# A change to a kernel

A Trainium2 kernel in Tile. Each change is traced through the code before it is run; then its result is given, and at the end why.

## The inputs

From the reference program:

~~~python
D_MODEL = 1024
BATCH = 1
SEQ = 1024
DEPTH = 1
GRID_W = 64
CTX_LEN = 256
EPS = 1e-6
N_MOD = 9
D_FF = 2816
HEAD_DIM = 64
N_Q_HEADS = 8
N_KV_HEADS = 2
GROUP = N_Q_HEADS // N_KV_HEADS
ATT_WIDTH = N_Q_HEADS * HEAD_DIM
KV_WIDTH = N_KV_HEADS * HEAD_DIM
Q_BLOCK = 128
ROPE_THETA = 10000.0
ROPE_PAIRS = HEAD_DIM // 4
ATT_SCALE = HEAD_DIM ** -0.5
HG_HEADS = 4
HG_DK = 128
HG_DV = 128
HG_WIDTH = HG_HEADS * HG_DK
HG_VWIDTH = HG_HEADS * HG_DV
HG_SCALE = HG_DK ** -0.5
CHUNK = 64
IN_SPLITS = (ATT_WIDTH, KV_WIDTH, KV_WIDTH, HG_WIDTH, HG_VWIDTH, HG_WIDTH, HG_WIDTH, HG_VWIDTH, D_MODEL, D_MODEL)
D_IN = sum(IN_SPLITS)
kernel_name = "hybrid_gqa_hgrn2_macaron_prefix_block"
_drawn_inputs = setup_inputs
def setup_inputs(seed: int = 0) -> dict:
    key = jax.random.key(seed)
    ks = jax.random.split(key, 20)
    nrm = lambda k, shape, s: jax.random.normal(k, shape, jnp.float32) * s
    gain = lambda k, shape: 1.0 + 0.02 * jax.random.normal(k, shape, jnp.float32)
    return {
        "x": nrm(ks[0], (BATCH, SEQ, D_MODEL), 1.0),
        "c": nrm(ks[1], (BATCH, D_MODEL), 1.0),
        "ctx": nrm(ks[2], (BATCH, CTX_LEN, D_MODEL), 1.0),
        "c_ctx": nrm(ks[3], (D_MODEL,), 1.0),
        "w_mod": nrm(ks[4], (DEPTH, D_MODEL, N_MOD * D_MODEL), 0.5 * D_MODEL ** -0.5),
        "b_mod": nrm(ks[5], (DEPTH, N_MOD * D_MODEL), 0.02),
        "norm_pre": gain(ks[6], (DEPTH, 3, D_MODEL)),
        "norm_post": gain(ks[7], (DEPTH, 3, D_MODEL)),
        "ffn_w_gate": nrm(ks[8], (DEPTH, 2, D_MODEL, D_FF), D_MODEL ** -0.5),
        "ffn_w_up": nrm(ks[9], (DEPTH, 2, D_MODEL, D_FF), D_MODEL ** -0.5),
        "ffn_w_down": nrm(ks[10], (DEPTH, 2, D_FF, D_MODEL), D_FF ** -0.5),
        "w_in": nrm(ks[11], (DEPTH, D_MODEL, D_IN), D_MODEL ** -0.5),
        "q_norm": gain(ks[12], (DEPTH, HEAD_DIM)),
        "k_norm": gain(ks[13], (DEPTH, HEAD_DIM)),
        "hg_lower_bound": nrm(ks[14], (2, DEPTH + 1, HG_WIDTH), 0.1),
        "hg_norm": gain(ks[15], (DEPTH, HG_DV)),
        "w_att_out": nrm(ks[16], (DEPTH, ATT_WIDTH, D_MODEL), ATT_WIDTH ** -0.5),
        "w_hg_out": nrm(ks[17], (DEPTH, HG_VWIDTH, D_MODEL), HG_VWIDTH ** -0.5),
        "w_o": nrm(ks[18], (DEPTH, D_MODEL, D_MODEL), D_MODEL ** -0.5),
    }
def setup_inputs(seed=0):
    import zlib
    import numpy as np
    out = dict(_drawn_inputs(seed))
    spreads = {}
    factors = {'ctx': 4.752,
     'norm_pre': 5.996,
     'norm_post': 7.37,
     'q_norm': 8.0,
     'k_norm': 8.0,
     'hg_lower_bound': 8.0,
     'hg_norm': 8.0}
    for name, (base, spread) in spreads.items():
        noise = np.random.default_rng([zlib.crc32(name.encode()), seed]).standard_normal(out[name].shape)
        drawn = base * np.exp(spread * noise) if base else spread * noise
        out[name] = __import__('jax').numpy.asarray(drawn.astype(out[name].dtype))
    for name, factor in factors.items():
        out[name] = (out[name] * factor).astype(out[name].dtype)
    return out
~~~

## The kernel

This version passes the check below. Parts that the changes do not touch are left out, as marked.

~~~python
from contextlib import ExitStack
import concourse.bass as bass
import concourse.tile as tile
from concourse import mybir
from concourse.masks import make_identity
from concourse._compat import with_exitstack
F32 = mybir.dt.float32
R = mybir.dt.float32r
U8 = mybir.dt.uint8
I32 = mybir.dt.int32
BF16 = mybir.dt.bfloat16
AF = mybir.ActivationFunctionType
ALU = mybir.AluOpType
AX = mybir.AxisListType
PSUM = bass.MemoryType.PSUM
DRAM = bass.MemoryType.DRAM
P = 128
D = 1024
KT = D // P
SEQ = 1024
NCTX = 256
T = SEQ + NCTX
DFF = 2816
NF = DFF // P
EPS = 1e-6
RSQRT_SEED = float(0x5F3759DF)
CHUNK = 64
NQH = 8
NKV = 2
HD = 64
NKT = T // P
KV_W = 128
HG_SCALE = 128 ** -0.5
ATT_SCALE = HD ** -0.5
HGH = 4
TOK_COLS = ((0, 256), (256, 512), (512, 768), (1280, 1536), (1536, 1792))
COL_COLS = ((768, 1280), (1792, 5376))
B_HQ, B_FF, B_FB, B_G, B_GA, B_GB = 0, 4, 8, 12, 16, 24
CH = ((0, 512), (512, 512), (1024, 256))
LAST = ((1, 256, 256),)
TAIL = 256
FULL = tuple((i, 0, n) for i, (_, n) in enumerate(CH))
def f32(ap):
    return ap.bitcast(F32)
@with_exitstack
def hybrid_block(ctx: ExitStack, tc: tile.TileContext, xT, cc, cols, w_mod, w_gate, w_up, w_down, w_tok, w_col,
# ... lines 47 to 49 left out
    const = ctx.enter_context(tc.tile_pool(name="const", bufs=1))
    up = ctx.enter_context(tc.tile_pool(name="u", bufs=1))
    stp = ctx.enter_context(tc.tile_pool(name="stage", bufs=3))
    dram = ctx.enter_context(tc.tile_pool(name="dram", bufs=1, space=DRAM))
    uc_ctx = ExitStack()
    ucp = uc_ctx.enter_context(tc.tile_pool(name="uc", bufs=1, side="right"))
    ident = const.tile([P, P], F32, name="ident")
    make_identity(nc, ident)
    ident_r = const.tile([P, P], R, name="ident_r")
    dve.tensor_copy(ident_r, ident)
    ones = const.tile([P, P], F32, name="ones")
    dve.memset(ones, 1.0)
    x1T = dram.tile([D, T], F32, name="x1T")
    x2T = dram.tile([D, SEQ], F32, name="x2T")
    q_d = dram.tile([SEQ, 512], F32, name="q_d")
    oatt_d = dram.tile([512, SEQ], F32, name="oatt_d")
    ohg_d = dram.tile([512, SEQ], F32, name="ohg_d")
    hq_d = dram.tile([512, SEQ], F32, name="hq_d")
    hg_d = dram.tile([512, SEQ], F32, name="hg_d")
    hv_d = dram.tile([T, 512], F32, name="hv_d")
    f_d = [dram.tile([512, T], F32, name=f"f{i}_d") for i in range(2)]
    gate_d = [dram.tile([D, SEQ], F32, name=f"gate{i}_d") for i in range(2)]
    uh = [(up if i < 2 else ucp).tile([P, KT, n], R, name=f"uh{i}") for i, (_, n) in enumerate(CH)]
    ul = [(up if i < 2 else ucp).tile([P, KT, n], R, name=f"ul{i}") for i, (_, n) in enumerate(CH)]
    def load_w(wp, src, a, eng=dve):
        st = stp.tile([P, 1024], F32, name="st")
        sp.dma_start(out=st, in_=src)
        hi = wp.tile([P, 1024], R, name="w")
        lo = wp.tile([P, 1024], R, name="w")
        act.copy(hi, st)
        eng.tensor_tensor(lo, st, f32(hi), op=ALU.subtract)
        return (hi.rearrange("p (a b) -> p a b", a=a), lo.rearrange("p (a b) -> p a b", a=a))
    def rows_p(ap):
        return ap.rearrange("(a p) b -> p a b", p=P)
    def term(ps, t, first, last):
        lh, ll, rh, rl = t
        pe.matmul(ps, lh, rh, start=first, stop=False)
        pe.matmul(ps, lh, rl, start=False, stop=False)
        pe.matmul(ps, ll, rh, start=False, stop=last)
    def mm3(ps, terms):
        for i, t in enumerate(terms):
            term(ps, t, i == 0, i == len(terms) - 1)
    def evac(k, dst, src):
        if k % 2:
            dve.tensor_copy(dst, src)
        else:
            act.copy(dst, src)
    col = const.tile([P, 137], F32, name="col")
# ... lines 98 to 100 left out
    lb = const.tile([P, 2, HGH], F32, name="lb")
    oml = const.tile([P, 2, HGH], F32, name="oml")
    le = const.tile([P, 2, 2, HGH], F32, name="le")
    mods = const.tile([P, 9, KT, 2], F32, name="mods")
    gpre = const.tile([P, 3, KT, 2], F32, name="gpre")
    gpost = const.tile([P, 3, KT, 2], F32, name="gpost")
    def lower_bounds(raw):
        sp.dma_start(out=raw, in_=cols[:, 121:137])
        lbr = raw.rearrange("p (a e h) -> p a e h", a=2, e=2)
        dve.tensor_tensor(lb, lbr[:, :, 0], lbr[:, :, 1], op=ALU.max)
        for e in range(2):
            dve.tensor_tensor(le[:, :, e], lbr[:, :, e], lb, op=ALU.subtract)
        act.activation(le, le, AF.Exp)
        dve.tensor_tensor(lb, le[:, :, 0], le[:, :, 1], op=ALU.add)
        dve.reciprocal(lb, lb)
        dve.tensor_tensor(lb, lb, le[:, :, 0], op=ALU.mult)
        dve.tensor_scalar(oml, lb, -1.0, 1.0, op0=ALU.mult, op1=ALU.add)
    def finish_mod(m, ds, ss):
        i, kind = divmod(m, 3)
        shape = [P, ds.stop - ds.start, ss.stop - ss.start]
        def wide(v):
            return v[:, ds].unsqueeze(2).broadcast_to(shape)
        md = mods[:, m, ds, ss]
        dve.tensor_tensor(md, md, wide(bias_c[:, m]), op=ALU.add)
        if kind == 1:
            dve.scalar_tensor_tensor(gpre[:, i, ds, ss], md, 1.0, wide(npre[:, i]), op0=ALU.add, op1=ALU.mult)
        elif kind == 2:
            dve.scalar_tensor_tensor(gpost[:, i, ds, ss], md, 1.0 if i == 1 else 0.5, wide(npost[:, i]),
                                     op0=ALU.mult, op1=ALU.mult)
    def dot(st, junk, row, out):
        dve.scalar_tensor_tensor(junk, st, 1.0, row, op0=ALU.mult, op1=ALU.mult, accum_out=out)
    def mod_first(d, s, st, split=False):
        for m in (1, 0):
            t = st()
            sp.dma_start(out=t, in_=w_mod[m * KT + d])
            to = mods[:, m, d, s:s + 1]
            if split and m == 0:
                pool.tensor_tensor(t, t, crow[s], op=ALU.mult)
                act.activation(t, t, AF.Copy, accum_out=to)
            else:
                dot(t, t, crow[s], to)
            finish_mod(m, slice(d, d + 1), slice(s, s + 1))
    def mod_stream(ms, junkp):
        halves = []
        def step(m, d):
            ss = range(2 if m < 5 else 1)
            st = stp.tile([P, D], F32, name="st")
            sp.dma_start(out=st, in_=w_mod[m * KT + d])
            if d == 0:
                halves[:] = [const.tile([P, 2, KT], F32, name="mh", bufs=2)]
# ... lines 151 to 155 left out
            if d == KT - 1:
                for s in ss:
                    dve.tensor_tensor(mods[:, m, :, s], mods[:, m, :, s], halves[0][:, s], op=ALU.add)
                finish_mod(m, slice(0, KT), slice(0, len(ss)))
        return [(lambda m=m, d=d: step(m, d)) for m in ms for d in range(KT)]
    def rsqrt(r, src, width):
        w = const.tile([P, 32], F32, name="nw", bufs=4)
        n = r.shape[-1]
        t, q = w[:, 0:n], w[:, 16:16 + n]
        dve.tensor_scalar(t, src, 1.0 / width, EPS, op0=ALU.mult, op1=ALU.add)
        ri = r.bitcast(I32)
        dve.tensor_scalar(ri, t.bitcast(I32), -0.5, RSQRT_SEED, op0=ALU.mult, op1=ALU.add)
        for _ in range(3):
            dve.scalar_tensor_tensor(q, r, -0.5, r, op0=ALU.mult, op1=ALU.mult)
            dve.tensor_tensor(q, q, t, op=ALU.mult)
            dve.scalar_tensor_tensor(r, q, 1.5, r, op0=ALU.add, op1=ALU.mult)
    class Norms:
        def __init__(self, tp, psp, nacc=2, nsq=2, nxt=3, ndg=2, dgw=256, dg='dg'):
            self.dg = dg
            self.tp, self.psp, self.bufs, self.dgw = tp, psp, dict(acc=nacc, sq=nsq, xt=nxt, dg=ndg), dgw
            self.todo = []
        def tile(self, name, n):
            return self.tp.tile([P, self.dgw if name == "dg" else 512], F32, name=name, bufs=self.bufs[name])[:, 0:n]
        def bank(self):
            return self.psp.tile([P, 512], F32, name="cb")
        def columns(self, accs, n, width):
            nt = n // P
            ps = self.bank()
            for g in range(nt):
                for j, acc in enumerate(accs):
                    pe.matmul(ps[:, g:g + 1], acc[:, g * P:(g + 1) * P], ones[:, 0:1], start=(j == 0),
                              stop=(j == len(accs) - 1))
            r = const.tile([P, 4], F32, name="rc", bufs=4)[:, 0:nt]
            rsqrt(r, ps[:, 0:nt], width)
            return r
        def diag(self, accs, n, width):
            r = self.columns(accs, n, width)
            dg = self.tile(self.dg, n)
            for g in range(n // P):
                dve.tensor_scalar(dg[:, g * P:(g + 1) * P], ident, r[:, g:g + 1], None, op0=ALU.mult)
            return dg
        def spread(self, dg, n):
            ps = self.bank()[:, 0:n]
            for g in range(n // P):
                pe.matmul(ps[:, g * P:(g + 1) * P], ones, dg[:, g * P:(g + 1) * P], start=True, stop=True)
            return ps
        def squares(self, y, c0, n, j, acc):
            yj = y[:, 2 * j:2 * j + 2, c0:c0 + n]
            sq = (acc if j == 0 else self.tile("sq", 2 * n)).rearrange("p (a b) -> p a b", a=2)
            act.activation(sq, yj, AF.Square)
            if j:
                a3 = acc.rearrange("p (a b) -> p a b", a=2)
                dve.tensor_tensor(a3, a3, sq, op=ALU.add)
        def chain(self, sub, y, post, src, dst, pre):
            i, c0, n = sub
# ... lines 211 to 213 left out
            def halves(acc):
                return [acc[:, 0:n], acc[:, n:2 * n]]
            acc = self.tile("acc", 2 * n)
# ... lines 217 to 222 left out
            acc = self.tile("acc", 2 * n) if pre is not None else None
            for j in range(nj):
                xt = self.tile("xt", 2 * n).rearrange("p (a b) -> p a b", a=2)
                sp.dma_start(out=xt, in_=rows_p(src[2 * j * P:(2 * j + 2) * P, o:o + n]))
                yj = y[:, 2 * j:2 * j + 2, c0:c0 + n]
                for e in range(2):
                    yd = yj[:, e]
                    dve.scalar_tensor_tensor(yd, yd, gpost[:, post, 2 * j + e, s:s + 1], r, op0=ALU.mult, op1=ALU.mult)
                pool.tensor_tensor(yj, yj, xt, op=ALU.add)
                if pre is not None:
                    self.squares(y, c0, n, j, acc)
            sp.dma_start(out=rows_p(dst[:, o:o + n]), in_=y[:, :, c0:c0 + n])
            if pre is not None:
# ... lines 236 to 240 left out
                for j in range(nj):
# ... lines 242 to 247 left out
                    act.copy(hj, yj)
                    pool.tensor_tensor(ul[i][:, 2 * j:2 * j + 2, c0:c0 + n], yj, f32(hj), op=ALU.subtract)
        def add(self, *args, **kw):
            g = self.chain(*args, **kw)
            self.todo.append([g, next(g), args[0][0]])
        def pump(self):
            for it in list(self.todo):
                it[1] -= 1
                if it[1] < 0:
                    try:
                        it[1] = next(it[0])
                    except StopIteration:
                        self.todo.remove(it)
        def drain(self, chunks=(0, 1, 2)):
            while any(it[2] in chunks for it in self.todo):
                self.pump()
    def ffn(which, chunks, heads, ends, ys, wp, hp, psA, psB, finish, start, pump, tasks=(), before=lambda sub: None):
# ... lines 265 to 267 left out
        def work():
            slots[1] += 1
            while slots[0] - len(tasks) < min(slots[0], slots[0] * slots[1] / slots[2]):
                tasks.pop(0)()
        def gu(ws, sub, k_outer=False, pump=None):
            i, c0, n = sub
            cs_ = slice(c0, c0 + n)
            acc = [[psA.tile([P, 512], F32, name="bank")[:, 0:n] for _ in range(2)] for _ in ws]
            if k_outer:
# ... lines 277 to 289 left out
            for pg, pu in acc:
                sl = hp.tile([P, 512], F32, name="sl", bufs=2)[:, 0:n]
                hh, hl = [hp.tile([P, 512], R, name="h")[:, 0:n] if i < 2 else hp.tile([P, 256], R, name="hc", bufs=4)
# ... lines 293 to 300 left out
        def down(ws, hs, sub, d, first, urgent=False):
            i, c0, n = sub
            py = psB.tile([P, 512], F32, name="y")[:, 0:n]
            mm3(py, [(w[0][:, d, :], w[1][:, d, :], h[0], h[1]) for w, h in zip(ws, hs)])
            yd = ys[i][:, d, c0:c0 + n]
            with tc.high_priority(None if urgent else 0):
                if first:
                    act.copy(yd, py)
                else:
                    dve.tensor_tensor(yd, py, yd, op=ALU.add)
        def gcol(wsrc, f):
            return load_w(wp, wsrc[which, f], KT)
        def row(f):
            return load_w(wp, w_down[which, f], KT)
        def block(b, todo):
            fs = (2 * b, 2 * b + 1)
            hs = {sub[0]: [] for sub in todo}
            for f in fs:
                w = (gcol(w_gate, f), gcol(w_up, f))
                for sub in todo:
                    hs[sub[0]] += gu([w], sub, pump=pump)
                    work()
            ws = [row(f) for f in fs]
            for d in range(0, KT, 2):
                for sub in todo:
# ... lines 326 to 330 left out
        def block_by_chunk(b, todo):
            fs = (2 * b, 2 * b + 1)
            gw = [(gcol(w_gate, f), gcol(w_up, f)) for f in fs]
            ws = []
            for j, sub in enumerate(todo):
# ... lines 336 to 339 left out
                hs = gu(gw, sub, k_outer=(b == 0), pump=pump)
                ws = ws or [row(f) for f in fs]
                if b == 0 and j + 1 < len(todo):
                    start(todo[j + 1][0])
# ... lines 344 to 362 left out
    w1 = w1_ctx.enter_context(tc.tile_pool(name="w1", bufs=10))
    np_ = n1_ctx.enter_context(tc.tile_pool(name="ffn1n", bufs=1, side="right"))
    psN = n1_ctx.enter_context(tc.tile_pool(name="ps1c", bufs=2, space=PSUM, side="right"))
    nrm = Norms(np_, psN, dg='sq')
    ys = [None] * 3
    for i, cm in ((1, n1_ctx), (0, y1_ctx), (2, y1_ctx)):
        yp = cm.enter_context(tc.tile_pool(name=f"ffn1y{i}", bufs=1, side="right"))
        ys[i] = yp.tile([P, KT, CH[i][1]], F32, name=f"y{i}")
    with f1_ctx:
        hp = f1_ctx.enter_context(tc.tile_pool(name="ffn1", bufs=8))
        psA = f1_ctx.enter_context(tc.tile_pool(name="ps1a", bufs=4, space=PSUM))
        psB = f1_ctx.enter_context(tc.tile_pool(name="ps1y", bufs=2, space=PSUM))
        def sl(n):
            return hp.tile([P, 512], F32, name="sl", bufs=2)[:, 0:n]
        crow = [hp.tile([P, D], F32, name=f"crow{s}", bufs=1) for s in range(2)]
        rows = {}
        def fetch(i):
            o, n = CH[i]
            for j in range(KT // 2):
                sp.dma_start(out=ys[i][:, 2 * j:2 * j + 2, :], in_=rows_p(xT[2 * j * P:(2 * j + 2) * P, o:o + n]))
        def row_norms(i):
            n = CH[i][1]
            acc = nrm.tile("acc", n)
            for d in range(KT):
                sq = acc if d == 0 else nrm.tile("sq", n)
                act.activation(sq, ys[i][:, d, :], AF.Square)
                if d:
                    dve.tensor_tensor(acc, acc, sq, op=ALU.add)
            ps = nrm.spread(nrm.diag([acc], n, D), n)
            rows[i] = nrm.tile("acc", n)
            act.copy(rows[i], ps)
        def build_u(i, before):
            o, n = CH[i]
            s = 1 if i == 2 else 0
            for d in range(KT):
                before(d)
                u32 = nrm.tile("xt", n) if i in (2,) else sl(n)
                h = uh[i][:, d, :]
                pool.tensor_tensor(u32, ys[i][:, d, :], rows[i], op=ALU.mult)
                act.activation(u32, u32, AF.Identity, bias=mods[:, 0, d, s:s + 1], scale=gpre[:, 0, d, s:s + 1])
                act.copy(h, u32)
                pool.tensor_tensor(ul[i][:, d, :], u32, f32(h), op=ALU.subtract)
        spare = ys[2].rearrange("p a b -> p (a b)").rearrange("p (t d) -> p t d", d=D)
        turn = [0]
        def stage():
            return stp.tile([P, D], F32, name="st")
        def next_spare():
            turn[0] += 1
            return spare[:, turn[0] % 2] if turn[0] % 3 else stage()
# ... lines 412 to 415 left out
                def before(d):
                    mod_first(d, 0, next_spare)
                    if d == 4:
                        fetch(1)
                    if d == 7:
                        row_norms(1)
# ... lines 422 to 426 left out
                def before(d):
                    if d == 4:
                        row_norms(2)
                    mod_first(d, 1, stage)
# ... lines 431 to 433 left out
        sp.dma_start(out=crow[0], in_=cc[0:1].partition_broadcast(P))
        sp.dma_start(out=col, in_=cols)
        act.activation(crow[0], crow[0], AF.Silu)
        fetch(0)
        def finish1(sub):
            nrm.add(sub, ys[sub[0]], 0, xT, x1T, 1)
        tasks = mod_stream((2, 3, 4, 5, 6, 7, 8), lambda: nrm.tile("sq", 512))
        ffn(0, FULL, ((1, FULL),),
# ... lines 442 to 445 left out
    def tok_cols(wp, j, eng=dve):
        return [load_w(wp, w_tok[j, e], 4, eng) for e in range(2)]
    def proj_tok(ps, ws, i, t):
        a = ws[0][0].shape[1]
        ts = slice(t * P, (t + 1) * P)
        mm3(ps, [(uh[i][:, k, ts], ul[i][:, k, ts], ws[k // a][0][:, k % a, :], ws[k // a][1][:, k % a, :])
                 for k in range(KT)])
    def proj_T(ps, w, i):
        mm3(ps, [(w[0][:, k, :], w[1][:, k, :], uh[i][:, k, :], ul[i][:, k, :]) for k in range(KT)])
    class Fillers:
        def __init__(self, wp, ep, psF, eng=dve, alt=True):
            self.alt = alt
            self.eng, self.loads, self.loaded = eng, [], 0
            self.wp, self.ep, self.psF, self.todo, self.done, self.total = wp, ep, psF, [], 0, 0
        def bank(self):
            return self.psF.tile([P, 512], F32, name="fb")
        def stage(self):
            return self.ep.tile([P, 512], F32, name="ft", bufs=2)
        def cols(self, blk, j, dst, chunks):
            box = []
            def load():
                box.append(load_w(self.wp, w_col[blk + j], KT, self.eng))
            def one(i):
                o, n = CH[i]
                ps = self.bank()[:, 0:n]
                proj_T(ps, box[0], i)
                t = self.stage()[:, 0:n]
                with tc.high_priority():
                    evac(i if self.alt else 0, t, ps)
                sp.dma_start(out=dst[j * P:(j + 1) * P, o:o + n], in_=t)
            self.add(load, [(lambda i=i: one(i)) for i in chunks])
        def hv(self, c0):
            box = []
            def load():
                box.append(tok_cols(self.wp, 3 + c0 // 256, self.eng))
            def one(i, t):
                ps = self.bank()[:, 0:256]
                proj_tok(ps, box[0], i, t)
                s = self.stage()[:, 0:256]
                with tc.high_priority():
                    evac(t, s, ps)
                o = CH[i][0] + t * P
                sp.dma_start(out=hv_d[o:o + P, c0:c0 + 256], in_=s)
            self.add(load, [(lambda i=i, t=t: one(i, t)) for i in range(3) for t in range(CH[i][1] // P)])
        def add(self, load, items):
            g = len(self.loads)
            self.loads.append(load)
            self.todo += [(g, it) for it in items]
        def prefetch(self, g):
            while self.loaded <= min(g, len(self.loads) - 1):
                self.loads[self.loaded]()
                self.loaded += 1
        def next(self):
            g, it = self.todo.pop(0)
            self.prefetch(g + 1)
            it()
        def upto(self, frac):
            self.total = max(self.total, len(self.todo) + self.done)
            while self.todo and self.done < self.total * frac:
                self.done += 1
                self.next()
    def head_rms(tp, v, nh, gain, cs, out):
        w = 2 * nh * HD
        sq = tp.tile([P, 512], F32, name="sq", bufs=2)[:, 0:w]
        sq4 = sq.rearrange("p (t h d) -> p t h d", t=2, d=HD)
        act.activation(sq4, v, AF.Square)
        ss = const.tile([P, 16], F32, name="ssh", bufs=4)[:, 0:2 * nh]
        dve.tensor_reduce(ss, sq.rearrange("p (h d) -> p h d", d=HD), axis=AX.X, op=ALU.add)
        rsqrt(ss, ss, HD)
        rb = ss.rearrange("p (t h) -> p t h", t=2).unsqueeze(3).broadcast_to([P, 2, nh, HD])
# ... lines 516 to 519 left out
        n = tp.tile([P, 512], F32, name="nn", bufs=2)[:, 0:w]
# ... lines 521 to 523 left out
        for t in range(2):
# ... lines 525 to 527 left out
            for b in range(2):
                pool.tensor_tensor(st[:, :, :, b, :], nt[:, :, :, 1 - b, :],
                                   gt[:, :, b, :].unsqueeze(1).broadcast_to([P, nh, 2, 16]), op=ALU.mult)
        dve.tensor_tensor(out, n4, gc.unsqueeze(2).broadcast_to([P, 2, nh, HD]), op=ALU.mult)
        dve.tensor_tensor(out, out, sq4, op=ALU.add)
    with tc.tile_pool(name="mix", bufs=1, reuse_waits="tile") as mp, \
            tc.tile_pool(name="ps2a", bufs=2, space=PSUM, reuse_waits="tile") as psA, ExitStack() as att_ctx:
        qk_ctx = ExitStack()
        psQ = qk_ctx.enter_context(tc.tile_pool(name="psQ", bufs=4, space=PSUM, reuse_waits="tile"))
        qp = qk_ctx.enter_context(tc.tile_pool(name="qk", bufs=1, reuse_waits="tile"))
        def bank(dt=F32):
            return psA.tile([P, 512], dt, name="bank")
        rt = stp.tile([P, 1024], F32, name="st").rearrange("p (s t d) -> p s t d", s=2, t=8)
        gains = qp.tile([P, 2, HD], F32, name="gains")
        gcs = [qp.tile([P, 1024], F32, name=f"gcs{i}").rearrange("p (s t d) -> p s t d", s=2, t=8) for i in range(2)]
        kT = [mp.tile([P, T], R, name=f"kT{g}") for g in range(NKV)]
        vv = mp.tile([P, NKT, NKV, 2, HD], R, name="vv")
# ... lines 545 to 557 left out
        def rope(s, i, ti):
            return (gcs[s][:, 0, ti:ti + 2], gcs[s][:, 1, ti:ti + 2]) if i < 2 else None
        def pair(ws, i, t):
            ps = psQ.tile([P, 512], F32, name="qb")
            for e in range(2):
                proj_tok(ps[:, e * 256:(e + 1) * 256], ws, i, t + e)
            return ps.rearrange("p (t h d) -> p t h d", t=2, d=HD)
        def kv_pair(i, t):
            ti = CH[i][0] // P + t
            ps = pair(wkv, i, t)
            k32 = qp.tile([P, 2, NKV, HD], F32, name="k32", bufs=2)
            head_rms(qp, ps[:, :, 0:NKV], NKV, gains[:, 1], rope(1, i, ti), k32)
            khl = qp.tile([P, 2, NKV, 2, HD], R, name="khl", bufs=2)
# ... lines 571 to 573 left out
            for g in range(NKV):
                for e in range(2):
                    pe.transpose(pt[:, (2 * g + e) * P:(2 * g + e + 1) * P],
                                 khl[:, e, g].rearrange("p s d -> p (s d)"), ident_r)
            for g in range(NKV):
# ... lines 579 to 584 left out
        def q_pair(i, t, half):
            ti = CH[i][0] // P + t
            ps = pair(wq[half], i, t)
            q32 = qp.tile([P, 2, 256], F32, name="q32", bufs=2)
            head_rms(qp, ps, NQH // 2, gains[:, 0], rope(0, i, ti), q32.rearrange("p t (h d) -> p t h d", d=HD))
            sp.dma_start(out=rows_p(q_d[ti * P:(ti + 2) * P, half * 256:(half + 1) * 256]), in_=q32)
            for _ in range(2):
                nrm.pump()
# ... lines 593 to 600 left out
        psF = att_ctx.enter_context(tc.tile_pool(name="ps2f", bufs=2, space=PSUM, side="right", reuse_waits="tile"))
# ... lines 602 to 623 left out
        ap_ = att_ctx.enter_context(tc.tile_pool(name="att", bufs=1, reuse_waits="tile"))
        psO = att_ctx.enter_context(tc.tile_pool(name="ps2o", bufs=1, space=PSUM, reuse_waits="tile"))
        psS = att_ctx.enter_context(tc.tile_pool(name="psS", bufs=1, space=PSUM, reuse_waits="tile"))
        units = [(qb, h) for qb in range(4) for h in range(NQH)]
        qsrc = {}
        def load_q(n):
            qb, h = units[n]
            if h == 0:
                q32 = stp.tile([P, 1024], F32, name="st").rearrange("p (t d) -> p t d", t=2)
                sp.dma_start(out=q32, in_=q_d[qb * 256:(qb + 1) * 256, :].rearrange("(t p) d -> p t d", p=P))
                qsrc[qb] = q32
            qd = ap_.tile([P, 2, 2, 2, HD], R, name="qd", bufs=2)
            src = qsrc[qb][:, :, h * HD:(h + 1) * HD].unsqueeze(2).broadcast_to([P, 2, 2, HD])
            pool.tensor_scalar(qd[:, 0], src, 1.0, None, op0=ALU.mult)
            dve.tensor_tensor(qd[:, 1], src, f32(qd[:, 0]), op=ALU.subtract)
            pt = bank(R)
            for s in range(2):
                for t in range(2):
                    pe.transpose(pt[:, (s * 2 + t) * P:(s * 2 + t + 1) * P],
                                 qd[:, s, t].rearrange("p a d -> p (a d)"), ident_r)
            qT = ap_.tile([P, 512], R, name="qT", bufs=2)
            act.copy(qT, f32(pt))
            return qT
        def softmax(n, qT, t):
            g = units[n][1] // (NQH // NKV)
            S = psS.tile([P, 1536], F32, name="S")[:, 0:T]
            for c0 in range(0, T, 512):
                cs_ = slice(c0, min(c0 + 512, T))
                for s in range(2):
                    pe.matmul(S[:, cs_], qT[:, (s * 2 + t) * P:(s * 2 + t + 1) * P], kT[g][:, cs_],
                              start=(s == 0), stop=(s == 1))
            m = const.tile([P, 4], F32, name="mx", bufs=4)[:, 0:4]
            dve.reduce_max(m[:, 0:1], S, axis=AX.X)
            dve.tensor_scalar(m[:, 1:2], m[:, 0:1], -ATT_SCALE, None, op0=ALU.mult)
            pr = ap_.tile([P, T], F32, name="pr", bufs=4)
# ... lines 659 to 662 left out
        def prob_T(prob, kp):
            pt = bank()
            for a in range(2):
                kt = 2 * kp + a
                for t in range(2):
                    pe.transpose(pt[:, (a * 2 + t) * P:(a * 2 + t + 1) * P], prob[t][:, kt * P:(kt + 1) * P], ident)
            ph = ap_.tile([P, 2, 256], R, name="ph", bufs=3)
            pl = ap_.tile([P, 2, 256], R, name="pl", bufs=3)
            act.copy(ph.rearrange("p a q -> p (a q)"), pt)
            dve.tensor_tensor(pl.rearrange("p a q -> p (a q)"), pt, f32(ph).rearrange("p a q -> p (a q)"),
                              op=ALU.subtract)
            return ph, pl
        def att_v(n, po, kp, pp):
            g = units[n][1] // (NQH // NKV)
            for a in range(2):
                kt = 2 * kp + a
                v2 = vv[:, kt, g].rearrange("p s d -> p (s d)")
                pe.matmul(po, v2, pp[0][:, a], start=(kt == 0), stop=False)
                pe.matmul(po, v2, pp[1][:, a], start=False, stop=(kt == NKT - 1))
        qT = load_q(0)
        prob = [softmax(0, qT, t) for t in range(2)]
        for n, (qb, h) in enumerate(units):
# ... lines 685 to 689 left out
            po = psO.tile([P, 256], F32, name="po")
# ... lines 691 to 702 left out
            ob = ap_.tile([P, 256], F32, name="ob", bufs=2)[0:HD]
            act.copy(ob, po[HD:P, :])
            dve.tensor_tensor(ob, po[0:HD, :], ob, op=ALU.add)
            sp.dma_start(out=oatt_d[h * HD:(h + 1) * HD, qb * 256:(qb + 1) * 256], in_=ob)
            prob = nxt
# ... lines 708 to 711 left out
    wp = out_ctx.enter_context(tc.tile_pool(name="hgw", bufs=4, reuse_waits="tile"))
    ep = out_ctx.enter_context(tc.tile_pool(name="hge", bufs=1, reuse_waits="tile"))
    psF = out_ctx.enter_context(tc.tile_pool(name="ps3f", bufs=2, space=PSUM, reuse_waits="tile"))
    with tc.tile_pool(name="hg", bufs=1, reuse_waits="tile") as hp, \
            tc.tile_pool(name="psH", bufs=6, space=PSUM, reuse_waits="tile") as psH:
        fl = Fillers(wp, ep, psF, pool, False)
        for j in range(KT):
            fl.cols(B_GA, j, gate_d[0], (0, 1))
            fl.cols(B_GB, j, gate_d[1], (0, 1))
        calls = [0]
        def fill():
            calls[0] += 1
            fl.upto(calls[0] / 64)
        lower_bounds(hp.tile([P, 16], F32, name="lbr"))
        m01 = hp.tile([P, T + 1], BF16, name="m01")
        pool.memset(m01, 1.0)
        pool.memset(m01[:, 0::CHUNK], 0.0)
        masks = [hp.tile([P, 512], U8, name=f"mask{i}") for i in range(2)]
        mst = stp.tile([P, 1024], F32, name="st")
        sp.dma_start(out=mst[:, 0:512], in_=mask_f)
        sp.dma_start(out=mst[:, 512:1024], in_=mask_b)
        for i in range(2):
            dve.tensor_copy(masks[i], mst[:, i * 512:(i + 1) * 512])
        ST = [hp.tile([P, 8, P], F32, name=f"ST{i}") for i in range(2)]
        for i in range(2):
            pool.memset(ST[i], 0.0)
        def hbank():
            return psH.tile([P, 512], F32, name="hb")
        def w4(name, bufs=2):
            return hp.tile([P, SEQ], F32, name=name, bufs=bufs)
        def table(*args, **kw):
            tc.stamp_issue_order_token(act.activation(*args, **kw).ins, "tables")
        def load_head(h):
            rows = slice(h * P, (h + 1) * P)
            fs = []
            for d in range(2):
                t = hp.tile([P, T], F32, name="fs", bufs=3)
                sp.dma_start(out=t, in_=f_d[d][rows, :])
                fs.append(t)
            q = hp.tile([P, SEQ], F32, name="q", bufs=1)
            g = hp.tile([P, SEQ], F32, name="g", bufs=2)
            vt = hp.tile([P, NKT, P], F32, name="vt", bufs=2)
            sp.dma_start(out=q, in_=hq_d[rows, :])
            sp.dma_start(out=vt, in_=hv_d[:, rows].rearrange("(b p) d -> p b d", p=P))
            sp.dma_start(out=g, in_=hg_d[rows, :])
            table(fs[0], fs[0], AF.Sigmoid)
            sq = w4("sg", 1)
            table(sq, q, AF.Sigmoid)
            table(fs[1], fs[1], AF.Sigmoid)
            sg = w4("sg", 1)
            table(sg, g, AF.Sigmoid)
            tc.stamp_issue_order_token(act.preload_act_table_set("natural_log_exp_and_others").ins, "tables")
            dve.scalar_tensor_tensor(q, q, HG_SCALE, sq, op0=ALU.mult, op1=ALU.mult)
            pool.tensor_tensor(g, g, sg, op=ALU.mult)
            return fs, q, g, vt
        def prep(h, d, fs, q):
            act.activation(fs, fs, AF.Identity, scale=oml[:, d, h:h + 1], bias=lb[:, d, h:h + 1])
            k = hp.tile([P, T], F32, name="k", bufs=2)
            dve.tensor_scalar(k, fs, -1.0, 1.0, op0=ALU.mult, op1=ALU.add)
            table(fs, fs, AF.Ln)
            b = hp.tile([P, T], F32, name="b", bufs=2)
            if d == 0:
                dve.tensor_tensor_scan(b, m01[:, 0:T], fs, 0.0, op0=ALU.mult, op1=ALU.add)
            else:
                dve.tensor_tensor_scan(b[:, ::-1], m01[:, 1:T + 1][:, ::-1], fs[:, ::-1], 0.0,
                                       op0=ALU.mult, op1=ALU.add)
            mid, last = (31, 63) if d == 0 else (32, 0)
            b3 = b.rearrange("p (c t) -> p c t", t=CHUNK)
            x3 = b3[:, 0:16]
            fx = fs[:, 0:SEQ]
            dve.tensor_tensor(fx.rearrange("p (c t) -> p c t", t=CHUNK), x3,
                              x3[:, :, mid:mid + 1].broadcast_to([P, 16, CHUNK]), op=ALU.subtract)
            f, s_ = (0, 1) if d == 0 else (1, 0)
            dec = hp.tile([P, 52], F32, name="dec", bufs=2)
            em, el = dec[:, 20:36], dec[:, 36:52]
            dve.tensor_copy(dec[:, 0:20], b3[:, :, last])
            dve.tensor_copy(em, x3[:, :, mid])
            dve.tensor_tensor(el, dec[:, 0:16], em, op=ALU.subtract)
            bc = b3[:, 16:20]
            dve.tensor_tensor(bc, bc, dec[:, 16:20].unsqueeze(2).broadcast_to([P, 4, CHUNK]), op=ALU.subtract)
            act.activation(dec, dec, AF.Exp)
            qt = w4("qt")
            act.activation(qt, fx, AF.Exp)
            act.activation(fx, fx, AF.Exp, scale=-1.0)
            bx = b[:, SEQ:T]
            act.activation(bx, bx, AF.Exp, scale=-1.0)
            dec2 = hp.tile([P, 10], F32, name="dec2", bufs=2)
            dve.tensor_tensor(dec2, dec[:, 0:20:2], dec[:, 1:20:2], op=ALU.mult)
            dve.tensor_tensor(qt, qt, q, op=ALU.mult)
            dve.tensor_tensor(fx, fx, k[:, 0:SEQ], op=ALU.mult)
            dve.tensor_tensor(bx, bx, k[:, SEQ:T], op=ALU.mult)
            bf = bc[:, f::2]
            dve.tensor_tensor(bf, bf, dec[:, 16 + s_:20:2].unsqueeze(2).broadcast_to([P, 2, CHUNK]), op=ALU.mult)
            def wide(v, n):
                return v.unsqueeze(2).broadcast_to([P, n, CHUNK])
            k3, t3 = (t.rearrange("p (c t) -> p c t", t=CHUNK) for t in (fx, qt))
            q2 = hp.tile([P, 512], F32, name="q2", bufs=2)
            k1 = hp.tile([P, 512], F32, name="k1", bufs=2)
            dve.tensor_tensor(k1.rearrange("p (c t) -> p c t", t=CHUNK), k3[:, f::2], wide(el[:, f::2], 8), op=ALU.mult)
            dve.tensor_tensor(q2.rearrange("p (c t) -> p c t", t=CHUNK), t3[:, s_::2], wide(em[:, s_::2], 8),
                              op=ALU.mult)
            dve.tensor_tensor(el[:, f::2], el[:, f::2], dec[:, s_:16:2], op=ALU.mult)
            dve.tensor_tensor(em[:, s_::2], em[:, s_::2], dec[:, f:16:2], op=ALU.mult)
            dve.tensor_tensor(x3, k3, wide(el, 16), op=ALU.mult)
            qb = w4("qb", 3)
            dve.tensor_tensor(qb.rearrange("p (c t) -> p c t", t=CHUNK), t3, wide(em, 16), op=ALU.mult)
            return fx, qt, qb, b, q2, k1, dec2
        def mix(d, vt, fx, qt, qb, b, q2, k1, dec2):
            f, s_ = (0, 1) if d == 0 else (1, 0)
            ps = hbank()
            kr = slice(f * CHUNK, (f + 1) * CHUNK)
            for i in range(8):
                c_ = slice(i * CHUNK, (i + 1) * CHUNK)
                pe.matmul(ps[kr, c_], k1[:, c_], q2[:, c_], start=True, stop=True)
            act.copy(ST[d][kr, :, s_ * CHUNK:(s_ + 1) * CHUNK], ps[kr].rearrange("p (b t) -> p b t", t=CHUNK))
            ps = hbank()
            H = CHUNK // 2
            parts = ((f * H, 0, CHUNK), (s_ * H, s_ * H, H))
            for i in range(16):
                row, col = (i % 2) * CHUNK, (i // 2) * CHUNK
                for r0, t0, tn in parts:
                    c0 = i * CHUNK
                    pe.matmul(ps[row + r0:row + r0 + H, col + t0:col + t0 + tn], fx[:, c0 + r0:c0 + r0 + H],
                              qt[:, c0 + t0:c0 + t0 + tn], start=True, stop=True, tile_position=(0, row + r0))
            p3 = ps.rearrange("p (b t) -> p b t", t=CHUNK)
            m3 = masks[d].rearrange("p (b t) -> p b t", t=CHUNK)
            for j in range(2):
                for r0, t0, tn in parts:
                    rs = slice(j * CHUNK + r0, j * CHUNK + r0 + H)
                    dve.copy_predicated(ST[d][rs, :, j * CHUNK + t0:j * CHUNK + t0 + tn], m3[rs, :, t0:t0 + tn],
                                        p3[rs, :, t0:t0 + tn])
            fill()
            order = [8, 9] + list(range(8)) if d == 0 else [9, 8] + list(range(7, -1, -1))
            groups = [order[0:4], order[4:8], order[8:9]]
            Sp = hp.tile([P, 8, P], F32, name="Sp", bufs=2)
            state = []
            def to_tokens(blks):
                ps = hbank()
                for i, bk in enumerate(blks):
                    pe.transpose(ps[:, i * P:(i + 1) * P], b[:, bk * P:(bk + 1) * P], ident)
                n = len(blks) * P
                kt = hp.tile([P, 512], F32, name="kt", bufs=2)
                act.copy(kt[:, 0:n], ps[:, 0:n])
                return kt
            def update(blks, kt):
                ps = hbank()
                for i, bk in enumerate(blks):
                    pe.matmul(ps[:, i * P:(i + 1) * P], kt[:, i * P:(i + 1) * P], vt[:, bk, :], start=True, stop=True)
                for i, bk in enumerate(blks):
                    ds = ps[:, i * P:(i + 1) * P]
                    if not state:
                        nxt = hp.tile([P, P], F32, name="s0", bufs=2)
                        dve.tensor_copy(nxt, ds)
                    else:
                        nxt = Sp[:, order[len(state) + 1], :]
                        dve.scalar_tensor_tensor(nxt, state[-1], dec2[:, bk:bk + 1], ds, op0=ALU.mult, op1=ALU.add)
                    state.append(nxt)
            kts = [to_tokens(groups[0])]
            fill()
            for j in range(3):
                if j < 2:
                    kts.append(to_tokens(groups[j + 1]))
                fill()
                update(groups[j], kts[j])
            return qb, Sp
        def head_out(h, vt, g, dirs):
            rows = slice(h * P, (h + 1) * P)
            ss = hp.tile([P, 8], F32, name="ss", bufs=2)
            pss = []
            for half in range(2):
                ps = hbank()
                for i in range(4):
                    bk = half * 4 + i
                    o = ps[:, i * P:(i + 1) * P]
                    for d, (qb, Sp) in enumerate(dirs):
                        pe.matmul(o, ST[d][:, bk, :], vt[:, bk, :], start=(d == 0), stop=False)
                        pe.matmul(o, qb[:, bk * P:(bk + 1) * P], Sp[:, bk, :], start=False, stop=(d == 1))
                sq = hp.tile([P, 512], F32, name="sq", bufs=2)
                act.activation(sq, ps, AF.Square)
                dve.reduce_sum(ss[:, half * 4:half * 4 + 4], sq.rearrange("p (b e) -> p b e", e=P), axis=AX.X)
                pss.append((ps, sq))
            fill()
            r = hp.tile([P, 8], F32, name="rr", bufs=2)
            rsqrt(r, ss, P)
            for half, (ps, on) in enumerate(pss):
                dve.tensor_tensor(on.rearrange("p (b e) -> p b e", e=P), ps.rearrange("p (b e) -> p b e", e=P),
                                  r[:, half * 4:half * 4 + 4].unsqueeze(2).broadcast_to([P, 4, P]), op=ALU.mult)
            fill()
            for half, (_, on) in enumerate(pss):
                cs_ = slice(half * 512, half * 512 + 512)
                ps = hbank()
                for i in range(4):
                    pe.transpose(ps[:, i * P:(i + 1) * P], on[:, i * P:(i + 1) * P], ident)
                og = g[:, cs_]
                dve.scalar_tensor_tensor(og, ps, col[:, 120:121], og, op0=ALU.mult, op1=ALU.mult)
                sp.dma_start(out=ohg_d[rows, cs_], in_=og)
        for _ in range(4):
# ... lines 909 to 911 left out
        for h in range(HGH):
            fs, q, g, vt = heads[h]
            nxt = prep(h, 1, fs[1], q)
            dirs = [mix(0, vt, *ready)]
            if h + 1 < HGH:
                heads.append(load_head(h + 1))
                ready = prep(h + 1, 0, heads[h + 1][0][0], heads[h + 1][1])
            dirs.append(mix(1, vt, *nxt))
            head_out(h, vt, g, dirs)
    w2_ctx = ExitStack()
    wp = w2_ctx.enter_context(tc.tile_pool(name="ffn2w", bufs=12, side="right", reuse_waits="tile"))
    with tc.tile_pool(name="mrg", bufs=1, reuse_waits="tile") as mp, \
            tc.tile_pool(name="ps4m", bufs=4, space=PSUM, reuse_waits="tile") as psM:
        src = [[None, None], [None, None]]
        fl.upto(1)
        for b, dsrc in enumerate((oatt_d, ohg_d)):
            for i in range(2):
                o, n = CH[i]
                hi = mp.tile([P, 4, 512], R, name=f"h{b}{i}")
                lo = mp.tile([P, 4, 512], R, name=f"l{b}{i}")
                for k2 in range(2):
                    st = stp.tile([P, 1024], F32, name="st").rearrange("p (a b) -> p a b", a=2)
                    sp.dma_start(out=st, in_=rows_p(dsrc[k2 * 256:(k2 + 1) * 256, o:o + n]))
                    ks = slice(k2 * 2, k2 * 2 + 2)
                    act.copy(hi[:, ks], st)
                    dve.tensor_tensor(lo[:, ks], st, f32(hi[:, ks]), op=ALU.subtract)
                src[i][b] = (hi, lo)
        for d in range(KT):
            cs_ = slice(d * P, (d + 1) * P)
            wh, wl = load_w(wp, w_mrg[d], KT)
            for i in range(2):
                o, n = CH[i]
                gts = []
                for b in range(2):
                    hi, lo = src[i][b]
                    ps = psM.tile([P, 512], F32, name="bank")
                    mm3(ps, [(wh[:, 4 * b + k, :], wl[:, 4 * b + k, :], hi[:, k, :], lo[:, k, :])
                             for k in range(4)])
                    gt = mp.tile([P, 512], F32, name="gt", bufs=5)
# ... lines 951 to 954 left out
                y = gts[0]
                pool.tensor_tensor(y, y, gts[1], op=ALU.add)
                act.copy(uh[i][:, d, :], y)
                dve.tensor_tensor(ul[i][:, d, :], y, f32(uh[i][:, d, :]), op=ALU.subtract)
    out_ctx.close()
    with tc.tile_pool(name="ffn2y", bufs=1, reuse_waits="tile") as yp, \
            tc.tile_pool(name="ps4a", bufs=4, space=PSUM, reuse_waits="tile") as psA, \
            tc.tile_pool(name="ps4y", bufs=2, space=PSUM, reuse_waits="tile") as psB, \
            tc.tile_pool(name="ps4c", bufs=2, space=PSUM, reuse_waits="tile") as psC:
        ys = [yp.tile([P, KT, 512], F32, name=f"y{i}") for i in range(2)]
        def bank():
            return psA.tile([P, 512], F32, name="bank")
        with tc.tile_pool(name="ffn2", bufs=10, reuse_waits="tile") as hp, w2_ctx:
            nrm = Norms(hp, psC, nxt=4)
            for i in range(2):
# ... lines 970 to 976 left out
                for sub in ((i, 0, 256), (i, 256, 256)):
                    nrm.add(sub, ys[i], 1, x1T, x2T, 2)
            kept = {}
            def keep_residual(sub):
                if sub != (0, 0, 512):
                    return
                for i, c0, n in LAST:
                    o = CH[i][0] + c0
                    tr = [bank() for _ in range(4)]
                    for q in range(2):
                        st = stp.tile([P, 1024], F32, name="st").rearrange("p (a b) -> p a b", a=4)
                        sp.dma_start(out=st, in_=rows_p(x2T[4 * q * P:4 * (q + 1) * P, o:o + n]))
                        for a in range(4):
                            for t in range(2):
                                pe.transpose(tr[2 * t + q][:, a * P:(a + 1) * P], st[:, a, t * P:(t + 1) * P], ident)
                    kept[c0] = [hp.tile([P, 512], F32, name="xk", bufs=4) for _ in range(4)]
                    for k in range(4):
                        evac(k, kept[c0][k], tr[k])
            def close_out(sub):
# ... lines 996 to 998 left out
                acc = nrm.tile("acc", 2 * n)
                tr = [bank() for _ in range(4)]
                for j in range(KT // 2):
                    nrm.squares(y, c0, n, j, acc)
                    for e in range(2):
# ... lines 1004 to 1006 left out
                        for t in range(2):
                            pe.transpose(tr[2 * t + d // 4][:, d % 4 * P:(d % 4 + 1) * P], yd[:, t * P:(t + 1) * P], ident)
                r = nrm.columns([acc[:, 0:n], acc[:, n:2 * n]], n, D)
                for k, xk in enumerate(kept[c0]):
                    t, half = divmod(k, 2)
                    dve.scalar_tensor_tensor(xk, tr[k], r[:, t:t + 1], xk, op0=ALU.mult, op1=ALU.add)
                    sp.dma_start(out=out_e[t * P:(t + 1) * P, half * 512:(half + 1) * 512], in_=xk)
            def finish2(sub):
                if sub in LAST:
                    close_out(sub)
                else:
                    nrm.add(sub, ys[sub[0]], 2, x2T, out_t, None)
            ffn(1, FULL[:2], ((2, FULL[0:1]), (2, FULL[1:2])), ((((0, 0, 512),),), (((1, 0, 256), (1, 256, 256)),)),
                ys, wp, hp, psA, psB, finish2, lambda i: None, nrm.pump, before=keep_residual)
            nrm.drain()
def consts():
    import numpy as np
    inv = (np.float32(10000.0) ** (-np.arange(16, dtype=np.float32) / np.float32(16))).astype(np.float32)
    row = np.repeat(np.arange(16, dtype=np.float32), 64)[:, None] * inv
    col = np.tile(np.arange(64, dtype=np.float32), 16)[:, None] * inv
    cos = np.concatenate([np.cos(row), np.cos(row), np.cos(col), np.cos(col)], axis=-1).astype(np.float32)
    sin = np.concatenate([-np.sin(row), np.sin(row), -np.sin(col), np.sin(col)], axis=-1).astype(np.float32)
    r = np.arange(128)[:, None] % CHUNK
    t = np.arange(512)[None, :] % CHUNK
    mf = (r <= t).astype(np.float32)
    mb = (r >= t).astype(np.float32)
    return {"cos_t": cos, "sin_t": sin, "mask_f": mf, "mask_b": mb}
def layout(a):
    import numpy as np
    def lines(*vs):
        return np.concatenate([v.reshape(-1, P) for v in vs]).T
    def cols(w, n=P):
        k, m = w.shape
        return w.reshape(k // P, P, m // n, n).transpose(2, 1, 0, 3)
# ... lines 1041 to 1059 left out
def kernel(**inputs):
    import numpy as np
    import concourse.bacc as bacc
    from concourse.bass_utils import run_bass_kernel_spmd
    nc = bacc.Bacc("TRN2", target_bir_lowering=False, num_devices=1, dynamic_dma_scratch_size=1024)
    arrays = {f"in_{k}": a for k, a in layout({k: np.asarray(a) for k, a in inputs.items()}).items()}
    args = [nc.dram_tensor(k, a.shape, mybir.dt.from_np(a.dtype), kind="ExternalInput").ap()
            for k, a in arrays.items()]
    out_t = nc.dram_tensor("out_0", (D, SEQ - TAIL), F32, kind="ExternalOutput").ap()
    out_e = nc.dram_tensor("out_1", (TAIL, D), F32, kind="ExternalOutput").ap()
# ... lines 1070 to 1075 left out
~~~

## The check

Each version is built for the chip and then run in the instruction-level simulator with its race detector on. The run must end, and the outputs must be finite and agree with the reference within bounds. A version can fail by a data race, a semaphore race, a deadlock, NaN or inf, wrong values, a read of memory that it has not written, or a refusal by the build. The simulator fills memory that was never written with NaN and refuses most reads of bytes that still belong to an earlier tile. Tile gives a tile its slot at its first write; tiles of one tag take their slots in the order in which the code first writes them, while other ready work may be reordered; a deadlock over slots is found when the kernel is built.

## Change 1, to the kernel above

~~~diff
--- before.py
+++ after.py
@@ -767,7 +767,7 @@
         def prep(h, d, fs, q):
             act.activation(fs, fs, AF.Identity, scale=oml[:, d, h:h + 1], bias=lb[:, d, h:h + 1])
             k = hp.tile([P, T], F32, name="k", bufs=2)
-            dve.tensor_scalar(k, fs, -1.0, 1.0, op0=ALU.mult, op1=ALU.add)
+            pool.tensor_scalar(k, fs, -1.0, 1.0, op0=ALU.mult, op1=ALU.add)
             table(fs, fs, AF.Ln)
             b = hp.tile([P, T], F32, name="b", bufs=2)
             if d == 0:
@@ -797,7 +797,7 @@
             act.activation(bx, bx, AF.Exp, scale=-1.0)
             dec2 = hp.tile([P, 10], F32, name="dec2", bufs=2)
             dve.tensor_tensor(dec2, dec[:, 0:20:2], dec[:, 1:20:2], op=ALU.mult)
-            dve.tensor_tensor(qt, qt, q, op=ALU.mult)
+            pool.tensor_tensor(qt, qt, q, op=ALU.mult)
             dve.tensor_tensor(fx, fx, k[:, 0:SEQ], op=ALU.mult)
             dve.tensor_tensor(bx, bx, k[:, SEQ:T], op=ALU.mult)
             bf = bc[:, f::2]
@@ -825,21 +825,14 @@
                 pe.matmul(ps[kr, c_], k1[:, c_], q2[:, c_], start=True, stop=True)
             act.copy(ST[d][kr, :, s_ * CHUNK:(s_ + 1) * CHUNK], ps[kr].rearrange("p (b t) -> p b t", t=CHUNK))
             ps = hbank()
-            H = CHUNK // 2
-            parts = ((f * H, 0, CHUNK), (s_ * H, s_ * H, H))
             for i in range(16):
-                row, col = (i % 2) * CHUNK, (i // 2) * CHUNK
-                for r0, t0, tn in parts:
-                    c0 = i * CHUNK
-                    pe.matmul(ps[row + r0:row + r0 + H, col + t0:col + t0 + tn], fx[:, c0 + r0:c0 + r0 + H],
-                              qt[:, c0 + t0:c0 + t0 + tn], start=True, stop=True, tile_position=(0, row + r0))
-            p3 = ps.rearrange("p (b t) -> p b t", t=CHUNK)
-            m3 = masks[d].rearrange("p (b t) -> p b t", t=CHUNK)
+                rs = slice((i % 2) * CHUNK, (i % 2 + 1) * CHUNK)
+                c_ = slice(i * CHUNK, (i + 1) * CHUNK)
+                pe.matmul(ps[rs, (i // 2) * CHUNK:(i // 2 + 1) * CHUNK], fx[:, c_], qt[:, c_], start=True, stop=True)
             for j in range(2):
-                for r0, t0, tn in parts:
-                    rs = slice(j * CHUNK + r0, j * CHUNK + r0 + H)
-                    dve.copy_predicated(ST[d][rs, :, j * CHUNK + t0:j * CHUNK + t0 + tn], m3[rs, :, t0:t0 + tn],
-                                        p3[rs, :, t0:t0 + tn])
+                rs = slice(j * CHUNK, (j + 1) * CHUNK)
+                dve.copy_predicated(ST[d][rs, :, rs], masks[d][rs].rearrange("p (b t) -> p b t", t=CHUNK),
+                                    ps[rs].rearrange("p (b t) -> p b t", t=CHUNK))
             fill()
             order = [8, 9] + list(range(8)) if d == 0 else [9, 8] + list(range(7, -1, -1))
             groups = [order[0:4], order[4:8], order[8:9]]
@@ -876,6 +869,8 @@
             return qb, Sp
         def head_out(h, vt, g, dirs):
             rows = slice(h * P, (h + 1) * P)
+            both = hp.tile([P, 8, P], F32, name="both")
+            pool.tensor_tensor(both, ST[0], ST[1], op=ALU.add)
             ss = hp.tile([P, 8], F32, name="ss", bufs=2)
             pss = []
             for half in range(2):
@@ -883,8 +878,8 @@
                 for i in range(4):
                     bk = half * 4 + i
                     o = ps[:, i * P:(i + 1) * P]
+                    pe.matmul(o, both[:, bk, :], vt[:, bk, :], start=True, stop=False)
                     for d, (qb, Sp) in enumerate(dirs):
-                        pe.matmul(o, ST[d][:, bk, :], vt[:, bk, :], start=(d == 0), stop=False)
                         pe.matmul(o, qb[:, bk * P:(bk + 1) * P], Sp[:, bk, :], start=False, stop=(d == 1))
                 sq = hp.tile([P, 512], F32, name="sq", bufs=2)
                 act.activation(sq, ps, AF.Square)
~~~

### Trace

**Step 1. The diff, hunk by hunk.**
(a) `prep`: `k = 1 - fs` moves from `dve` to `pool`. It touches tag `k` (2 slots) and `fs`, both [128,1280] F32.
(b) `prep`: `qt *= q` moves to `pool`. It touches `qt` and `q`, both [128,1024].
(c) `mix`: the 16×2 partial score matmuls become 16 full 64×64 matmuls into one `hb` bank. `parts`, `H`, `p3`, `m3` and `tile_position` go. `copy_predicated` now covers a whole 64×64 block per chunk.
(d) `head_out`: a new tag `both`, [128,8,128] F32, one slot, is written by `pool` from `ST[0] + ST[1]`.
(e) `head_out`: one matmul on `both` opens each accumulation group in place of one matmul per `ST[d]`.

**Step 2. Hunks (a) and (b): legality and order.**
All operands come from `hp`, which is SBUF, so GpSimd's lack of PSUM access does not matter. `pool.tensor_scalar` and `pool.tensor_tensor` both compute in F32.
Can `table(fs, fs, AF.Ln)` overwrite `fs` before the pool reads it? This is a write after a read on one tile, and Tile puts the semaphore between Activation and Pool from its access history.
`qt` is written by `act.activation(qt, fx, AF.Exp)`, then by pool, then read by `q2`, `qb` and the score matmul. All are accesses to the same tile and all are tracked.
`q` is written earlier by `dve.scalar_tensor_tensor(q, q, HG_SCALE, ...)`, which is also tracked. Each pool instruction reads only partitions its own cores hold. These two hunks close.

**Step 3. Hunk (d): who writes, who waits.**
The first write of `both` is the pool add, and its readers are the eight matmuls of that head.
With one slot, head 1's add waits for head 0's eight matmuls, which read only `both` and `vt` and write a bank. Nothing in head 0 waits on head 1's `both`, so there is no cycle.
Could `mix(0, ...)` of head 1 rewrite `ST[0]` before the add has read it? `ST` tiles are persistent, so that write waits on the add as a write after a read.
All of `ST` is initialised by `pool.memset(ST[i], 0.0)`, so the add reads no unwritten byte.

**Step 4. Space for `both` (4096 bytes per partition).**
- `u`: 4 × 16384 = 65536.
- `stage`: 12288.
- `const`, from the printed tiles and rounded to 32 bytes: about 4352.
- `hgw`: 16384. `hge`: 4096. These five make 102656.
- `hg`: lbr 64, m01 2592, masks 1024, ST 8192, fs 15360, q 4096, g 8192, vt 10240, sg 4096, k 10240, b 10240, dec 448, qt 8192, dec2 128, q2 and k1 8192, qb 12288, Sp 8192, kt 4096, s0 1024, ss and rr 128, sq 4096. These make 121120.

The sum is 223776, and with `both` it is 227872. The active size is 229376; less the kernel's `dynamic_dma_scratch_size=1024` it is 228352. A few hundred bytes stay free on the printed tiles. Lines 98 to 100 are not visible, so this is tight but shows no refusal.

**Step 5. Hunk (e): the accumulation group.**
For bk=0 the order is `both` with `start=True`, then d=0 `qb·Sp` with `stop=False`, then d=1 with `stop=True`. The group is closed before bk=1's start clears the bank's bits, so no open sum is lost.
The sum (ST0+ST1)·v equals ST0·v + ST1·v up to rounding. The arithmetic holds.

**Step 6. Hunk (c): shapes, banks and masks.**
- i=0: rows 0:64, columns 0:64, `fx[:, 0:64]`, `qt[:, 0:64]`.
- i=7: rows 64:128, columns 192:256.
- i=15: rows 64:128, columns 448:512.

The bank is fully covered, 512 F32 columns. `copy_predicated` for j=1 takes `ST[d][64:128, :, 64:128]`, the mask rows 64:128 and `ps[64:128]`, each [64,8,64]. The mask `r <= t` is unchanged. Entries with mask 0 keep the zero from the memset, so the selected values are the old ones.

**Step 7. What the removed `parts` left out.**
For d=0, f=0 and s_=1, so `parts` was ((0,0,64),(32,32,32)): rows 0:32 against all columns, rows 32:64 against columns 32:64 only. The quadrant s in 32:64, t in 0:32 was never multiplied. For d=1 the parts were ((32,0,64),(0,0,32)), which omits rows 0:32, columns 32:64. Both are wholly masked. Does computing them stay finite?

`fx` before Exp is b − b[mid] with mid = 31. Then `qt` = exp(b_t − b_31)·q and `fx` = exp(b_31 − b_s)·k. Since b falls along the chunk, `qt` is large for t<31 and `fx` is large for s>31. In every quadrant computed before, with s ≤ 31 or t ≥ 32, one factor has a non-positive exponent, so each product stays within one half-chunk's decay. In the new quadrant both exponents are positive, and the product is exp(b_t − b_s) over up to 63 steps.

**Step 8. Sizes with the given inputs.**
`hg_lower_bound` has spread 0.1 × 8 = 0.8, so the difference of the two entries has spread 1.13 and lb = sigmoid(difference). Over 512 channels and 2 directions, several channels have lb near 0.05, and some reach about 0.03.
`norm_pre` is scaled by 5.996, so gate logits have a spread of several units. `AF.Sigmoid` then saturates, and about half the tokens have f near lb.
For lb = 0.05, ln f is about −3.0 on half of 63 steps, so b_0 − b_63 is about 94. F32 overflows at exponent 88.7. For lb = 0.1, about 39 floor tokens of 63 are enough, which some of 16 chunks times many channels will show.

Each factor alone spans about 32 steps (near 47, rarely 80), so `fx` and `qt` remain finite as before. Their product, formed in the PE and accumulated in FP32 in PSUM, becomes ±inf, and opposite signs across the 128 channels can give NaN. The factors k (near 0.95 at a floor token) and q (scaled by `HG_SCALE` = 0.088) remove only a few units of exponent.

**Step 9. Does the non-finite value reach anything?**
It lies in the `hb` bank, which `copy_predicated` now reads as a data operand over the full block. The mask keeps it out of `ST`, so the final output may still be finite. Nevertheless inf or NaN is produced by an instruction on the way and is then read. The Trainium skill does not say how a predicated copy treats an unselected non-finite operand.

**Step 10. Weighing.**
Engines, order, accumulation and slots close, and space closes narrowly. The finding that remains is the masked quadrant, whose exponents exceed F32 range on these inputs under every schedule. The forecast is inf or NaN in the score bank in `mix`. The doubt is that the mask may hide it from a check that only looks at outputs.

Verdict before the run: it produces NaN or inf (chance of passing: 27 in 100).

### Result

The version produced NaN or inf.

~~~text
NonfiniteError: hb_14565 has 28 nonfinite elements, 0.08544921875%
~~~

## Trying a fix

Steps 7 to 9 found it. In `hb_14565`, 28 elements at 0.08544921875% imply 32768, the 64 × 512 operand `ps[rs]` of `copy_predicated`. The repair neither computes nor reads the masked quadrant: both restrictions by `parts` return.

~~~diff
--- before.py
+++ after.py
@@ -826,12 +826,19 @@
             act.copy(ST[d][kr, :, s_ * CHUNK:(s_ + 1) * CHUNK], ps[kr].rearrange("p (b t) -> p b t", t=CHUNK))
             ps = hbank()
+            H = CHUNK // 2
+            parts = ((f * H, 0, CHUNK), (s_ * H, s_ * H, H))
             for i in range(16):
-                rs = slice((i % 2) * CHUNK, (i % 2 + 1) * CHUNK)
-                c_ = slice(i * CHUNK, (i + 1) * CHUNK)
-                pe.matmul(ps[rs, (i // 2) * CHUNK:(i // 2 + 1) * CHUNK], fx[:, c_], qt[:, c_], start=True, stop=True)
+                row, col = (i % 2) * CHUNK, (i // 2) * CHUNK
+                for r0, t0, tn in parts:
+                    c0 = i * CHUNK
+                    pe.matmul(ps[row + r0:row + r0 + H, col + t0:col + t0 + tn], fx[:, c0 + r0:c0 + r0 + H],
+                              qt[:, c0 + t0:c0 + t0 + tn], start=True, stop=True, tile_position=(0, row + r0))
+            p3 = ps.rearrange("p (b t) -> p b t", t=CHUNK)
+            m3 = masks[d].rearrange("p (b t) -> p b t", t=CHUNK)
             for j in range(2):
-                rs = slice(j * CHUNK, (j + 1) * CHUNK)
-                dve.copy_predicated(ST[d][rs, :, rs], masks[d][rs].rearrange("p (b t) -> p b t", t=CHUNK),
-                                    ps[rs].rearrange("p (b t) -> p b t", t=CHUNK))
+                for r0, t0, tn in parts:
+                    rs = slice(j * CHUNK + r0, j * CHUNK + r0 + H)
+                    dve.copy_predicated(ST[d][rs, :, j * CHUNK + t0:j * CHUNK + t0 + tn], m3[rs, :, t0:t0 + tn],
+                                        p3[rs, :, t0:t0 + tn])
             fill()
             order = [8, 9] + list(range(8)) if d == 0 else [9, 8] + list(range(7, -1, -1))
~~~

The score bank again receives only the three 32 × 32 quadrants whose decay is bounded, and `copy_predicated` reads only those, so neither the overflow nor stale bytes are read. The GpSimd operations and the `both` sum stay. No tile is added, so the narrow space total is unchanged. A later race or a rounding excess from `both` could have been hidden, but Tile orders the accesses and the sum is algebraically the same. Chance of passing: 93 in 100.

The patched version passed the check.

The count of 32768 alone does not name the instruction, because the operand `ps[kr]` of the `act.copy` in `mix` is 64 × 512 too. The patch settles it, because it leaves that copy and its matmuls alone. The run confirms that restoring `parts` removes the nonfinite elements, with `both` and the two GpSimd operations kept; the patched version was not run on a chip. The patch cures the fault. It gives up hunk (c), the full-block score matmul and copy, and adds no wait of its own. Hunks (a), (b), (d) and (e) passed together, so no run tested one alone. No other printed place needs the same repair.

## Why change 1 failed

The deciding rule is F32 range, from the code's arithmetic, together with the checker's refusal of nonfinite elements: a mask applied after the matmul cannot undo the value in the bank. Before the change `parts` protected these lines, since each quadrant left had at least one non-positive exponent. The masks exclude all of the added quadrant; what a chip's output would be was not run.

The trace in hindsight. The trace's forecast was right. Steps 7 and 8 decided it. Step 8's gate statistics are estimates, since the `norm_pre` scaling acts through left-out lines; the runs confirm the nonfinite values, not those figures.

Step 4's total leaves a few hundred bytes on the printed tiles; what the left-out lines might add is unseen. The build did finish, and the patched version keeps `both`, which settles space. Step 9's doubt about output remains: the checker stopped at the bank.

To carry over. When a change replaces partial matmuls by a full block that is masked afterwards, bound the exponents of the newly computed entries on the given inputs: a mask applied after the matmul does not keep an overflow out of the bank.
